# A change to a kernel

A Trainium2 kernel in raw Bass. Each change is traced through the code before it is run; then its result is given, and at the end why.

## The inputs

From the reference program:

~~~python
D_MODEL = 1024
BATCH = 1
SEQ = 1024
DEPTH = 1
DEC_BATCH = 8
DEC_SEQ = 16
PAST_LEN = 2048
CHUNK = 64
Q_BLOCK = 128
HEAD_DIM = 64
N_HEADS_A = 8
N_HEADS_B = 8
WIDTH_A = N_HEADS_A * HEAD_DIM
WIDTH_B = N_HEADS_B * HEAD_DIM
MIX_WIDTH = WIDTH_A + WIDTH_B
IN_DIM = 4 * WIDTH_A + N_HEADS_A + 4 * WIDTH_B
EPS = 1e-6
FORGET_BIAS_INIT = 3.0
kernel_name = "fox_stickbreak_hybrid_stream_step"
_drawn_inputs = setup_inputs
def setup_inputs(seed: int = 0) -> dict:
    key = jax.random.key(seed)
    ks = jax.random.split(key, 16)
    nrm = lambda k, shape: jax.random.normal(k, shape, jnp.float32)
    cache_a = (DEPTH, DEC_BATCH, PAST_LEN, N_HEADS_A, HEAD_DIM)
    cache_b = (DEPTH, DEC_BATCH, PAST_LEN, N_HEADS_B, HEAD_DIM)
    return {
        "x_prompt": nrm(ks[0], (BATCH, SEQ, D_MODEL)),
        "x_sample": nrm(ks[1], (DEC_BATCH, DEC_SEQ, D_MODEL)),
        "cache_fox_k": nrm(ks[2], cache_a),
        "cache_fox_v": nrm(ks[3], cache_a),
        "cache_fox_logf": jax.nn.log_sigmoid(FORGET_BIAS_INIT + nrm(ks[4], (DEPTH, DEC_BATCH, PAST_LEN, N_HEADS_A))),
        "cache_sb_k": nrm(ks[5], cache_b),
        "cache_sb_v": nrm(ks[6], cache_b),
        "norm_g": 1.0 + 0.01 * nrm(ks[7], (DEPTH, D_MODEL)),
        "w_in": nrm(ks[8], (DEPTH, D_MODEL, IN_DIM)) * D_MODEL ** -0.5,
        "b_f": FORGET_BIAS_INIT + 0.1 * nrm(ks[9], (DEPTH, N_HEADS_A)),
        "out_norm_a": 1.0 + 0.01 * nrm(ks[10], (DEPTH, WIDTH_A)),
        "out_norm_b": 1.0 + 0.01 * nrm(ks[11], (DEPTH, WIDTH_B)),
        "w_out": nrm(ks[12], (DEPTH, MIX_WIDTH, D_MODEL)) * MIX_WIDTH ** -0.5,
        "final_norm_g": 1.0 + 0.01 * nrm(ks[13], (D_MODEL,)),
    }
def setup_inputs(seed=0):
    import zlib
    import numpy as np
    out = dict(_drawn_inputs(seed))
    spreads = {}
    factors = {'norm_g': 5.707,
     'out_norm_a': 61.212,
     'out_norm_b': 61.87,
     'final_norm_g': 29.968,
     'cache_fox_logf': 5.071}
    for name, (base, spread) in spreads.items():
        noise = np.random.default_rng([zlib.crc32(name.encode()), seed]).standard_normal(out[name].shape)
        drawn = base * np.exp(spread * noise) if base else spread * noise
        out[name] = __import__('jax').numpy.asarray(drawn.astype(out[name].dtype))
    for name, factor in factors.items():
        out[name] = (out[name] * factor).astype(out[name].dtype)
    return out
~~~

## The kernel

This version passes the check below. Parts that the changes do not touch are left out, as marked.

~~~python
from contextlib import ExitStack
import concourse.bass as bass
from concourse import mybir
F32 = mybir.dt.float32
F32R = mybir.dt.float32r
BF16 = mybir.dt.bfloat16
ALU = mybir.AluOpType
ACT = mybir.ActivationFunctionType
AX = mybir.AxisListType
P = 128
EPS = 1e-6
MASKED = -(2.0 ** 100)
LOWEST = -3.0e38
def build(nc, x_prompt, x_sample, cache_fox_k, cache_fox_v, cache_fox_logf, cache_sb_k, cache_sb_v,
          norm_g, w_in, b_f, out_norm_a, out_norm_b, w_out, final_norm_g,
          y_prompt, y_sample, fk_p, fv_p, ff_p, sk_p, sv_p, fk_s, fv_s, ff_s, sk_s, sv_s, stages=4):
    _, SEQ, D = x_prompt.shape
    _, DB, PAST, H, HD = cache_fox_k.shape
    DS = x_sample.shape[1]
    KD = D // P
    TP = SEQ // P
    T = TP + 1
    TOK = T * P
    W = H * HD
    NPAIR = H // 2
    IN = w_in.shape[2]
    SCALE = HD ** -0.5
    KEYS = PAST + DS
    CH = PAST // 512
    assert (DB * DS, W, KD, TP, CH, H) == (P, 512, 8, 8, 4, 8)
    BLOCK_AT = [0, W, 2 * W, 3 * W + H, 4 * W + H, 5 * W + H, 6 * W + H, 7 * W + H]
    F_AT = 3 * W
    NB = len(BLOCK_AT)
    q_d = nc.dram_tensor("q_scratch", (TOK, 2 * W), F32).ap()
    z_d = nc.dram_tensor("z_scratch", (TOK, 2 * W), F32).ap()
    c_d = nc.dram_tensor("c_scratch", (H, SEQ), F32).ap()
# ... lines 37 to 42 left out
    def rows(ap):
        return ap[0].rearrange("b s h d -> (b s) (h d)")
    fkp, fvp, skp, svp = rows(fk_p), rows(fv_p), rows(sk_p), rows(sv_p)
    fks, fvs, sks, svs = rows(fk_s), rows(fv_s), rows(sk_s), rows(sv_s)
    def block_rows(c, rows, sample):
        kind, g = c % 4, c // 4
        if kind in (0, 3):
            return (z_d if kind else q_d)[rows, g * W:g * W + W]
        at = [[[fkp, fks], [skp, sks]], [[fvp, fvs], [svp, svs]]][kind - 1][g][sample]
        return at if sample else at[rows]
    sems = ExitStack()
    def sem(name):
        return sems.enter_context(nc.semaphore(name))
    def allocator(stack, kind):
        make = nc.sbuf_tensor if kind == "sbuf" else nc.psum_tensor
        return lambda name, shape, dt: stack.enter_context(make(name, shape, dt))
    with sems, ExitStack() as keep:
# ... lines 60 to 78 left out
        m_stat = sb("m_stat", [P, 3, T, 4], F32)
# ... lines 80 to 101 left out
        o_nat = sb_o("o_nat", [P, T, D], F32)
# ... lines 103 to 148 left out
        zt = sb4("zt", [P, 2, D], F32)
# ... lines 150 to 156 left out
        junk = sb4("junk", [P, D], F32)
        four.close()
        bank = allocator(keep, "psum")("bank", [P, 8, 512], F32)
        U, TR = 0, 4
        SC, PTB, PV, MI = 0, 4, 6, 7
        DSC, DNEW, MIX = 4, 6, 7
        def flat(ap):
            return ap.rearrange("p a b -> p (a b)")
# ... lines 165 to 180 left out
        lf_stored, c8_stored = sem("lf_stored"), sem("c8_stored")
        def plain_wait(eng, semaphore, value):
            eng.wait_ge(semaphore, value)
            eng.nop(nofuse=True)
        def x_rows(t):
            return xp_v[t] if t < TP else xs_v
        def sp_project(sp):
            def load_x(t):
                if t >= 2:
                    sp.wait_ge(h_ready, t - 1)
                sp.dma_start(x_in[:, t % 2, :], x_rows(t)).then_inc(x_loaded[t % 2], 16)
            def load_w(c, half):
                if c >= 1:
                    sp.wait_ge(wlo_done, 2 * (c - 1) + half + 1)
                sp.dma_start(w_raw[:, half], w_v[:, half * 4:half * 4 + 4, BLOCK_AT[c]:BLOCK_AT[c] + W]
                             ).then_inc(w_loaded[half], 16)
            def store(c, r, s):
                sp.wait_ge(u_moved, 9 * c + 3 * r + s + 1)
                sample = isinstance(r, int) and 3 * r + s == TP
                sp.dma_start(block_rows(c, bass.ds((3 * r + s) * P, P), sample), u_out[:, s, :]).then_inc(u_stored[s], 16)
            load_x(0)
            sp.dma_start(ng_b[:], norm_g.to_broadcast([P, D])
# ... lines 203 to 241 left out
        def act_project(act):
            def w_split(c, half):
                act.wait_ge(w_loaded[half], 16 * (c + 1))
                if not isinstance(c, int) or c >= 2:
                    act.wait_ge(u_ready, 9 * (c - 1))
                act.activation(w_hi[:, split_parity[0], half * 4:half * 4 + 4, :], w_raw[:, half], ACT.Copy
                               ).then_inc(whi_done, 1)
            split_parity = [0]
            def h_square(t):
                act.wait_ge(x_loaded[t % 2], 16 * (t // 2 + 1))
                if t >= 1:
                    act.wait_ge(htp_ready, 2 * t)
                act.activation(h_nat[:], x_in[:, t % 2, :], ACT.Square, accum_out=stat[:, t:t + 1]).then_inc(sq_done, 1)
            def h_hi(t):
                for b in range(2):
                    act.wait_ge(htp_ready, 2 * t + b + 1)
                    act.activation(hT_hi[:, 4 * b:4 * b + 4, t * P:t * P + P],
                                   bank[:, TR + b, :].rearrange("p (k s) -> p k s", k=4), ACT.Copy
                                   ).then_inc(hhi_done, 1)
            def u_move(c, t):
                act.wait_ge(u_ready, 9 * c + t + 1)
                if not isinstance(c, int) or 9 * c + t >= 3:
                    act.wait_ge(u_stored[t % 3], 16 * (3 * c + t // 3))
                act.activation(u_out[:, t % 3, :], bank[:, U + t % 3, :], ACT.Copy).then_inc(u_moved, 1)
            def block(c, par, split):
                for t in range(T):
                    u_move(c, t)
                    if split and t in (1, 4):
                        split_parity[0] = 1 - par
                        w_split(c + 1, 0 if t == 1 else 1)
# ... lines 272 to 307 left out
            def w_lo_part(c, half, par):
                dve.wait_ge(whi_done, 2 * c + half + 1)
                dve.tensor_tensor(w_lo[:, par, half * 4:half * 4 + 4, :], w_raw[:, half],
                                  w_hi[:, par, half * 4:half * 4 + 4, :].bitcast(F32), ALU.subtract
                                  ).then_inc(wlo_done, 1)
            def h_scale(t):
                dve.wait_ge(sq_done, t + 1)
                dve.tensor_scalar(stat[:, 16 + t:17 + t], stat[:, t:t + 1], 1.0 / D, EPS, ALU.mult, ALU.add
                                  ).then_inc(ms_done, 1)
                dve.wait_ge(rstd_done, t + 1)
                dve.scalar_tensor_tensor(out=h_nat[:], in0=x_in[:, t % 2, :], scalar=stat[:, 32 + t:33 + t],
                                         in1=ng_b[:], op0=ALU.mult, op1=ALU.mult).then_inc(h_ready, 1)
            def h_lo(t):
                for b in range(2):
                    dve.wait_ge(hhi_done, 2 * t + b + 1)
                    dve.tensor_tensor(hT_lo[:, 4 * b:4 * b + 4, t * P:t * P + P],
                                      bank[:, TR + b, :].rearrange("p (k s) -> p k s", k=4),
                                      hT_hi[:, 4 * b:4 * b + 4, t * P:t * P + P].bitcast(F32), ALU.subtract
                                      ).then_inc(hlo_done, 1)
# ... lines 327 to 358 left out
        def pool_project(pool):
            for t in range(T):
                pool.wait_ge(ms_done, t + 1)
                pool.tensor_tensor(stat[:, 32 + t:33 + t], stat[:, 16 + t:17 + t], neghalf[:, 0:1], ALU.pow
                                   ).then_inc(rstd_done, 1)
        def pe_project(pe):
            def h_transpose(t):
                pe.wait_ge(h_ready, t + 1)
                if t >= 1:
                    pe.wait_ge(hlo_done, 2 * t)
                for b in range(2):
                    for k in range(4):
                        mm = pe.transpose(bank[:, TR + b, k * P:k * P + P], h_nat[:, (4 * b + k) * P:(4 * b + k + 1) * P],
                                          ident[:])
                    mm.then_inc(htp_ready, 1)
            def multiply(c, t, par):
                if not isinstance(c, int) or 9 * c + t >= 3:
                    pe.wait_ge(u_moved, 9 * c + t - 2)
                for k in range(KD):
                    for n, (a, b) in enumerate(((hT_hi, w_hi), (hT_hi, w_lo), (hT_lo, w_hi))):
                        mm = pe.matmul(bank[:, U + t % 3, :], a[:, k, t * P:t * P + P], b[:, par, k, :],
                                       start=(k == 0 and n == 0), stop=(k == KD - 1 and n == 2))
                mm.then_inc(u_ready, 1)
            def block(c, par):
                pe.wait_ge(wlo_done, 2 * (c + 1))
                for t in range(T):
                    multiply(c, t, par)
# ... lines 386 to 413 left out
        PREP = [("k", 0, 0), ("k", 0, 1), ("q", 0, 1), ("q", 0, 0), ("k", 1, 0), ("k", 1, 1), ("q", 1, 1), ("q", 1, 0)]
        NU = TP
        TRB = [(TP - u + 1) // 2 for u in range(NU)]
        TRA = [sum(TRB[:u]) for u in range(NU + 1)]
        NTR = TRA[NU]
# ... lines 419 to 431 left out
        def pt_bank(p, u, n, sbg):
            lr = TRA[u] + n
            if sbg:
                return pt_moved_dve, NTR * 2 + NTR * (p - 4) + lr + 1
            return (pt_moved_dve if lr % 2 else pt_moved_act), NTR // 2 * p + lr // 2 + 1
        def sc_view(hh, n):
            return flat(bank[:, SC + 2 * hh:SC + 2 * hh + 2, :])[:, 0:n]
        def sp_prompt(sp):
# ... lines 440 to 444 left out
            def load_twice(dst, src, col, s):
                for hh in range(2):
                    rows_of = src[0:SEQ, bass.ds(col + hh * HD, HD)].rearrange("(t p) d -> p t d", p=P)
                    for half in range(2):
                        sp.dma_start(dst[:, :, hh, half * HD:half * HD + HD], rows_of).then_inc(s, 16)
            def load_qk(p, sbg):
                load_twice(k_nat, skp if sbg else fkp, (p - 4 if sbg else p) * P, k_loaded)
                load_twice(q_nat, q_d, p * P, q_loaded)
            def load_v(p, sbg):
                src = (svp if sbg else fvp)[:, bass.ds((p - 4 if sbg else p) * P, P)]
                sp.dma_start(v_nat[:], src.rearrange("(t p) e -> p t e", p=P)).then_inc(v_loaded, 16)
            load_qk(0, False)
            load_v(0, False)
            def load_c(p):
                row = c_d[bass.ds(2 * p, 2)].rearrange("h s -> (h s)").rearrange("(o n) -> o n", o=1)
                sp.dma_start(flat(c_b), row.to_broadcast([P, 2 * SEQ])).then_inc(cb_loaded, 16)
            load_c(0)
            with nc.allow_non_contiguous_dma(reason="1024 values in all"):
# ... lines 463 to 465 left out
            def next_pair(p, sbg):
                sp.wait_ge(prep_tp, 8 * (p + 1))
                load_qk(p + 1, sbg)
                sp.wait_ge(pv_done, NU * (p + 1))
                load_v(p + 1, sbg)
# ... lines 471 to 484 left out
        def pe_prompt(pe):
# ... lines 486 to 575 left out
            def turn_outputs(p, half):
                pe.wait_ge(ot_moved, 2 * p + half + 1)
                if first_pair(p) and half == 0:
                    pe.wait_ge(sn_moved, 4)
                else:
                    pe.wait_ge(on_done, 2 * p + half)
                for t in range(4):
                    mm = pe.transpose(bank[:, MI, t * P:t * P + P], oT[:, t * P:t * P + P], ident[:])
                mm.then_inc(otr_ready, 1)
# ... lines 585 to 603 left out
            pair(7, True, last=True)
        def wait_unit_free(eng, p, u):
            if u < 2:
                if not first_pair(p):
                    eng.wait_ge(pt_ready, NTR * p)
            else:
                eng.wait_ge(pt_ready, NTR * p + TRA[u - 1])
        def move_pt(eng, p, u, n, sbg):
            i = TP - 1 - u
            lr = TRA[u] + n
            w = 512 if 2 * n + 1 <= i else 256
            eng.wait_ge(pt_ready, NTR * p + lr + 1)
            if n == 0 or not sbg:
                if u > 0 or not first_pair(p):
                    eng.wait_ge(pv_done, NU * p + u)
            return pT[:, n, 0:w], bank[:, PTB + lr % 2, 0:w]
        def act_prompt(act):
            def prep(p):
                for m, (kind, hh, seg) in enumerate(PREP):
                    act.wait_ge(prep_tp, 8 * p + m + 1)
                    if m == 0 and not first_pair(p):
                        act.wait_ge(sc_ready, 16 * p)
                    dst = k_hl if kind == "k" else q_hh
                    act.activation(dst[:, hh, 512 * seg:512 * seg + 512], bank[:, SC + m % 4, :], ACT.Copy
                                   ).then_inc(prep_hi, 1)
            def softmax(p, u):
                n = (TP - u) * P
                if u == 0 and not first_pair(p):
                    act.wait_ge(rinv_done, 2 * p)
                for hh in range(2):
                    act.wait_ge(negmax_ready, 16 * p + 2 * u + hh + 1)
                    x = pr[:, u % 2, hh, 0:n]
                    act.activation(x, x, ACT.Exp, bias=negmax[:, u % 2, hh:hh + 1], scale=SCALE,
                                   accum_out=rowsum[:, TP - 1 - u, hh:hh + 1]).then_inc(pf_ready, 1)
            def sigmoids(p, u):
                n = (TP - u) * P
                wait_unit_free(act, p, u)
                for hh in range(2):
                    act.wait_ge(sc_ready, 16 * p + 2 * u + hh + 1)
                    act.activation(om[:, u % 2, hh, 0:n], sc_view(hh, n), ACT.Sigmoid, scale=-SCALE).then_inc(sig_step, 1)
                    act.activation(pr[:, u % 2, hh, 0:n], sc_view(hh, n), ACT.Sigmoid, scale=SCALE).then_inc(s_moved, 1)
            def move_o(p, half):
                act.wait_ge(pv_done, NU * p + 4 * half + 4)
                if not (first_pair(p) and half == 0):
                    act.wait_ge(otr_ready, 2 * p + half)
                act.activation(oT[:], bank[:, PV, :], ACT.Copy).then_inc(ot_moved, 1)
# ... lines 650 to 669 left out
        def dve_prompt(dve):
# ... lines 671 to 683 left out
            def prep(p):
                for m, (kind, hh, seg) in enumerate(PREP):
                    dve.wait_ge(prep_hi, 8 * p + m + 1)
                    cols = slice(512 * seg, 512 * seg + 512)
                    if kind == "q":
                        dve.tensor_tensor(q_ll[:, hh, cols], bank[:, SC + m % 4, :], q_hh[:, hh, cols].bitcast(F32),
                                          ALU.subtract).then_inc(prep_done, 1)
                    else:
                        dve.tensor_tensor(k_hl[HD:P, hh, cols], bank[HD:P, SC + m % 4, :],
                                          k_hl[HD:P, hh, cols].bitcast(F32), ALU.subtract).then_inc(prep_done, 1)
# ... lines 694 to 707 left out
            def scans(p, u):
                n = (TP - u) * P
                for hh in range(2):
                    dve.wait_ge(s_moved, 16 * p + 2 * u + hh + 1)
                    x = om[:, u % 2, hh, 0:n][:, ::-1]
                    dve.tensor_tensor_scan(x, x, x, 1.0, ALU.mult, ALU.bypass).then_inc(scan_done, 1)
# ... lines 714 to 729 left out
            def pair(p, sbg, last=False):
                for u in range(NU + 1):
                    if u < NU:
                        scans(p, u) if sbg else maxima(p, u)
                    if u >= 1:
                        for n in range(TRB[u - 1]):
                            if sbg or (TRA[u - 1] + n) % 2 == 1:
                                dve.tensor_copy(*move_pt(dve, p, u - 1, n, sbg)).then_inc(pt_moved_dve, 1)
                    if u == 5:
# ... lines 739 to 758 left out
            def pair(p):
                for u in range(NU):
                    n = (TP - u) * P
                    for hh in range(2):
                        pool.wait_ge(scan_done, 16 * (p - 4) + 2 * u + hh + 1)
                        x = pr[:, u % 2, hh, 0:n - 1]
                        pool.tensor_tensor(x, x, om[:, u % 2, hh, 1:n], ALU.mult).then_inc(pb_ready, 1)
# ... lines 766 to 778 left out
        K_IN = [cache_fox_k, cache_sb_k]
        V_IN = [cache_fox_v, cache_sb_v]
        NC1 = CH + 1
        def cache_chunk(cache, b, c):
            return cache[0, bass.ds(b, 1), c * 512:c * 512 + 512].rearrange("o (t p) h d -> p (o t) (h d)", p=P)
        def load_k(sp, n, g, b, c):
            if not (isinstance(n, int) and n == 0):
                sp.wait_ge(kt_ready, 16 * (n - 1) + 4 * c + 4)
            sp.dma_start(k_ring[:, c], cache_chunk(K_IN[g], b, c)).then_inc(kd_loaded[c], 16)
        def sp_decode(sp):
            def load_v(n, g):
                b = n - 8 * g
                for c in range(CH):
                    if isinstance(n, int) and n == 0:
                        if c == 0:
                            sp.wait_ge(chl_ready, 2)
                    else:
                        sp.wait_ge(vd_used, 4 * n - 3 + c)
                    sp.dma_start(v_ring[:, c], cache_chunk(V_IN[g], b, c)).then_inc(vd_loaded[c], 16)
                if not (isinstance(n, int) and n == 0):
                    sp.wait_ge(dpv_done, n)
                sp.dma_start(v_new[:], (svs if g else fvs)[bass.ds(b * DS, DS)]).then_inc(vn_loaded, 16)
            def step(n, gk, gv):
                if gk is not None:
                    for c in range(CH):
                        load_k(sp, n + 1, gk, n + 1 - 8 * gk, c)
                load_v(n, gv)
            step(0, 0, 0)
            with sp.Fori(1, 7) as n:
                step(n, 0, 0)
            step(7, 1, 0)
            with sp.Fori(8, 15) as n:
                step(n, 1, 1)
            step(15, None, 1)
        def decode_steps(eng, logits, outputs):
            logits(0, 0)
            logits(1, 0)
            outputs(0, 0)
            with eng.Fori(2, 8) as n:
                logits(n, 0)
                outputs(n - 1, 0)
            logits(8, 1)
            outputs(7, 0)
            with eng.Fori(9, 16) as n:
                logits(n, 1)
                outputs(n - 1, 1)
            outputs(15, 1)
        def pe_decode(pe):
            def turn_keys(n, c):
                pe.wait_ge(kd_loaded[c], 16 * (n + 1))
                for j in range(NPAIR):
                    if c or not (isinstance(n, int) and n == 0):
                        pe.wait_ge(kt_moved_dve if j % 2 else kt_moved_act, 8 * n + 2 * (c - 1) + j // 2 + 1)
                    for t in range(4):
                        mm = pe.transpose(bank[:, j, t * P:t * P + P], k_ring[:, c, t, j * P:j * P + P], ident[:])
                    mm.then_inc(kt_ready, 1)
            def dot(n, c, g):
                out = bank[:, DSC + c % 2, :] if c < CH else bank[:, DNEW, 0:DS]
                cols = slice(c * 512, c * 512 + 512) if c < CH else slice(PAST, KEYS)
                if c == 0:
                    pe.wait_ge(cur_ready, 3 * n + 3 if g == 0 else 8 + 2 * n + 2)
                    if isinstance(n, int) and n == 0:
                        pe.wait_ge(chl_ready, 2)
                if c < CH:
                    if c >= 2:
                        pe.wait_ge(dsc_moved, NC1 * n + c - 1)
                    elif not (isinstance(n, int) and n == 0):
                        pe.wait_ge(dsc_moved, NC1 * n - 2 + c - 1)
                    pe.wait_ge(kt_moved_act, 8 * n + 2 * c + 2)
# ... lines 848 to 857 left out
            def logits(n, g):
                turn_keys(n, 0)
                turn_keys(n, 1)
                dot(n, 0, g)
                turn_keys(n, 2)
                dot(n, 1, g)
                turn_keys(n, 3)
                for c in range(2, NC1):
                    dot(n, c, g)
            def outputs(m, g):
                pe.wait_ge(dps_ready if g else dpf_ready, m + 1 - 8 * g)
                last = isinstance(m, int) and m == 15
                pe.wait_ge(kt_moved_act, 8 * m + (8 if last else 16))
                pe.wait_ge(kt_moved_dve, 8 * m + (8 if last else 16))
# ... lines 872 to 877 left out
                pe.transpose(bank[0:DS, DNEW, P:2 * P], d_p[:, PAST:KEYS], ident[:]).then_inc(dpt_ready, 1)
                if isinstance(m, int) and m == 0:
                    pe.wait_ge(on_done, 2 * 2 * NPAIR)
                else:
# ... lines 882 to 899 left out
            decode_steps(pe, logits, outputs)
        def key_move(eng, n, c, j):
            eng.wait_ge(kt_ready, 16 * n + 4 * c + j + 1)
            if c >= 2:
                eng.wait_ge(dsc_ready, NC1 * n + c - 1)
            elif not (isinstance(n, int) and n == 0):
                eng.wait_ge(dsc_ready, NC1 * n - 2 + c)
            return kT[:, c % 2, j, :], bank[:, j, :]
        def logit_bank(c):
            return bank[:, DSC + c % 2, :] if c < CH else bank[:, DNEW, 0:DS]
        def logit_cols(c):
            return slice(c * 512, c * 512 + 512) if c < CH else slice(PAST, KEYS)
        def is_first(n):
            return isinstance(n, int) and n == 0
        def act_decode(act):
            act.wait_ge(otr_ready, 4 * NPAIR)
            def keys(n, c):
                for j in (0, 2):
                    act.activation(*key_move(act, n, c, j), ACT.Copy).then_inc(kt_moved_act, 1)
            def sigmoids(n, c):
                act.wait_ge(dsc_ready, NC1 * n + c + 1)
                if c == 0:
                    if isinstance(n, int):
                        act.wait_ge(dpf_ready, 8)
                    else:
                        act.wait_ge(dps_ready, n - 8)
                act.activation(d_om[:, logit_cols(c)], logit_bank(c), ACT.Sigmoid, scale=-SCALE).then_inc(dsig_step, 1)
                act.activation(d_s[:, logit_cols(c)], logit_bank(c), ACT.Sigmoid, scale=SCALE).then_inc(dsc_moved, 1)
            def logits(n, g):
# ... lines 929 to 939 left out
                else:
                    act.wait_ge(dneg_ready, n + 1)
                    if not is_first(n):
                        act.wait_ge(dinv_done, n)
                        act.wait_ge(dpt_ready, NC1 * n)
                    act.activation(d_p[:], d_s[:], ACT.Exp, bias=d_neg[:, 0:1], scale=SCALE, accum_out=d_sum[:]
                                   ).then_inc(dpf_ready, 1)
            decode_steps(act, logits, lambda m, g: None)
        def dve_decode(dve):
# ... lines 949 to 953 left out
            def keys(n, c):
                for j in (1, 3):
                    dve.tensor_copy(*key_move(dve, n, c, j)).then_inc(kt_moved_dve, 1)
            def maxima(n, c):
                if c == 0 and not is_first(n):
                    dve.wait_ge(dpf_ready, n)
                plain_wait(dve, dsc_ready, NC1 * n + c + 1)
                w = 512 if c < CH else DS
                dve.tensor_tensor_reduce(d_s[:, logit_cols(c)], logit_bank(c), zero[:, 0:1].to_broadcast([P, w]),
                                         1.0, LOWEST, ALU.add, ALU.max, d_max[:, c:c + 1]).then_inc(dsc_moved, 1)
# ... lines 964 to 979 left out
            def outputs(m, g):
                if g == 0:
                    dve.wait_ge(dpf_ready, m + 1)
                    if not is_first(m):
                        dve.wait_ge(od_moved, m)
                    dve.reciprocal(d_inv[:], d_sum[:]).then_inc(dinv_done, 1)
                for c in range(NC1):
                    dve.wait_ge(dpt_ready, NC1 * m + c + 1)
                    if c == 0 and not is_first(m):
                        dve.wait_ge(dpv_done, m)
                    if c < CH:
# ... lines 991 to 993 left out
                n = m + 1
                if not isinstance(n, int) or n < 16:
                    if g == 1 or (isinstance(m, int) and m == 7):
                        scan(n)
                dve.wait_ge(dpv_done, m + 1)
                if not is_first(m):
                    dve.wait_ge(dotr_ready, m)
                if g == 0:
# ... lines 1002 to 1006 left out
                for hh in range(2):
                    part = slice(hh * HD, hh * HD + HD)
                    src = bank[part, MIX, P:2 * P].rearrange("p (j h s) -> p j h s", j=NPAIR, h=2)[:, :, hh, :]
                    mv = dve.tensor_copy(oT_s[part, g, :, bass.ds((m - 8 * g) * DS, DS)], src)
                mv.then_inc(dot_moved, 1)
            def scan(n):
                dve.wait_ge(dsc_moved, NC1 * n + NC1)
                x = d_om[:, ::-1]
                dve.tensor_tensor_scan(x, x, x, 1.0, ALU.mult, ALU.bypass).then_inc(dscan_done, 1)
            decode_steps(dve, logits, outputs)
        def pool_decode(pool):
            pool.wait_ge(otr_ready, 4 * NPAIR)
            pool.wait_ge(sn_moved, 4)
            def current(n, g):
                b = n - 8 * g
                if not is_first(n):
                    pool.wait_ge(dsc_ready, NC1 * n)
                pool.tensor_copy(q_cur[:], qs[:, g, bass.ds(b, 1)].rearrange("p o j m -> p (o j) m")).then_inc(cur_ready, 1)
                pool.tensor_copy(kn_cur[:], kns[:, g, :, bass.ds(b * DS, DS)]).then_inc(cur_ready, 1)
                if g == 0:
                    pool.tensor_copy(pick_cur[:], pickf[:, bass.ds(b, 1)].rearrange("p o m -> p (o m)")).then_inc(cur_ready, 1)
            def product(n):
                pool.wait_ge(dscan_done, n - 7)
                pool.wait_ge(dpt_ready, NC1 * n)
                pool.tensor_tensor(d_p[:, 0:KEYS - 1], d_s[:, 0:KEYS - 1], d_om[:, 1:KEYS], ALU.mult).then_inc(dps_ready, 1)
# ... lines 1032 to 1042 left out
        wr_loaded = [sem(f"wr_loaded{c}") for c in range(4)]
        wohi_done, wolo_done = sem("wohi_done"), sem("wolo_done")
        z_loaded, xm_loaded = [sem("z_loaded0"), sem("z_loaded1")], [sem("xm_loaded0"), sem("xm_loaded1")]
        so_ready, so_moved = sem("so_ready"), sem("so_moved")
        msq_done, mms_done, mroot_done = sem("msq_done"), sem("mms_done"), sem("mroot_done")
        sg_done, zg_done, zs_done = sem("sg_done"), sem("zg_done"), sem("zs_done")
        y_ready, ytp_ready, yhi_done, ylo_done = sem("y_ready"), sem("ytp_ready"), sem("yhi_done"), sem("ylo_done")
        m_ready, xo_done, xsq_done, xms_done, xroot_done = (
            sem("m_ready"), sem("xo_done"), sem("xsq_done"), sem("xms_done"), sem("xroot_done"))
        yo_done, y_stored = sem("yo_done"), sem("y_stored")
        w_in_ring = k_ring[:, :, :, :].rearrange("p a b c -> p (a b c)").rearrange("p (k e) -> p k e", k=KD)
        OB = 2
        def sp_merge(sp):
            for c in range(4):
                sp.wait_ge(kt_ready, 16 * 16)
                sp.dma_start(w_in_ring[:, 2 * c:2 * c + 2, :], wo_v[:, 2 * c:2 * c + 2, :]).then_inc(wr_loaded[c], 16)
            sp.wait_ge(dot_moved, 16)
            sp.wait_ge(so_moved, 2)
            sp.dma_start(gn_b[:, 0:W], out_norm_a.to_broadcast([P, W])).then_inc(b_loaded, 16)
            sp.dma_start(gn_b[:, W:D], out_norm_b.to_broadcast([P, W])).then_inc(b_loaded, 16)
            sp.dma_start(fg_b[:], final_norm_g.rearrange("(o d) -> o d", o=1).to_broadcast([P, D])).then_inc(b_loaded, 16)
            def load(t, par):
                if not isinstance(t, int) or t >= 2:
                    sp.wait_ge(y_ready, 2 * (t - 1))
                    sp.wait_ge(xo_done, t - 1)
                sp.dma_start(zt[:, par], z_d[bass.ds(t * P, P)]).then_inc(z_loaded[par], 16)
                src = xs_v if isinstance(t, int) and t == TP else x_prompt[0, bass.ds(t * P, P)]
                sp.dma_start(xt[:, par], src).then_inc(xm_loaded[par], 16)
            def store(t):
                sp.wait_ge(yo_done, t + 1)
                dst = ys_v if isinstance(t, int) and t == TP else y_prompt[0, bass.ds(t * P, P)]
                sp.dma_start(dst, o_nat[:, bass.ds(t, 1)].rearrange("p o d -> p (o d)")).then_inc(y_stored, 16)
            load(0, 0)
            load(1, 1)
            with sp.Fori(1, TP // 2) as t2:
                for par in range(2):
                    load(2 * t2 + par, par)
                    store(2 * t2 + par - 2)
            load(TP, 0)
            for t in range(TP - 2, T):
                store(t)
            sp.wait_ge(y_stored, 16 * T)
        def act_merge(act):
            for c in range(4):
                act.wait_ge(wr_loaded[c], 16)
                if c == 0:
                    act.wait_ge(dps_ready, 8)
                act.activation(wo_hi[:, 2 * c:2 * c + 2, :], w_in_ring[:, 2 * c:2 * c + 2, :], ACT.Copy).then_inc(wohi_done, 1)
            act.wait_ge(so_moved, 2)
            def front(t, par):
                for g in range(2):
                    if not is_first(t) or g:
                        act.wait_ge(msq_done, 2 * t + g)
                    if g == 0 and not is_first(t) and not (isinstance(t, int) and t == 1):
                        act.wait_ge(xsq_done, t - 1)
                    act.activation(junk[:, g * W:g * W + W], o_nat[:, bass.ds(t, 1), g * W:g * W + W].rearrange("p o d -> p (o d)"),
                                   ACT.Square, accum_out=m_stat[:, 0, bass.ds(t, 1), g:g + 1].rearrange("p o d -> p (o d)")
                                   ).then_inc(msq_done, 1)
                act.wait_ge(z_loaded[par], 16 * ((t - par) // 2 + 1) if isinstance(t, int) else half_count(t, par))
                if not is_first(t):
                    act.wait_ge(zs_done, t)
                act.activation(sg[:], zt[:, par], ACT.Sigmoid).then_inc(sg_done, 1)
                for b in range(2):
                    act.wait_ge(ytp_ready, 2 * t + b + 1)
                    if b == 0 and not (isinstance(t, int) and t < 2):
                        act.wait_ge(m_ready, 2 * (t - 1))
                    act.activation(yT_hi[:, par, 4 * b:4 * b + 4, :], bank[:, b, :].rearrange("p (k s) -> p k s", k=4),
                                   ACT.Copy).then_inc(yhi_done, 1)
            def back(t, par):
                act.wait_ge(xo_done, t + 1)
                act.wait_ge(msq_done, 2 * (t + 2) if not (isinstance(t, int) and t == TP) else 2 * T)
                if not is_first(t):
                    act.wait_ge(xsq_done, t)
                act.activation(junk[:], o_nat[:, bass.ds(t, 1)].rearrange("p o d -> p (o d)"), ACT.Square,
                               accum_out=m_stat[:, 0, bass.ds(t, 1), 2:3].rearrange("p o d -> p (o d)")).then_inc(xsq_done, 1)
            merge_order(act, front, back)
        def merge_order(eng, front, back):
            front(0, 0)
            front(1, 1)
            back(0, 0)
            front(2, 0)
            back(1, 1)
            with eng.Fori(1, TP // 2) as t2:
                half[0] = t2
                front(2 * t2 + 1, 1)
                back(2 * t2, 0)
                front(2 * t2 + 2, 0)
                back(2 * t2 + 1, 1)
            back(TP, 0)
        half = [None]
        def half_count(t, par):
            return 16 * (half[0] + (1 if par else 2))
        def loads_of(t, par):
            return 16 * ((t - par) // 2 + 1) if isinstance(t, int) else half_count(t, par)
        def row(ap, t):
            return ap[:, bass.ds(t, 1)].rearrange("p o d -> p (o d)")
        def dve_merge(dve):
            for c in range(4):
                dve.wait_ge(wohi_done, c + 1)
                dve.tensor_tensor(wo_lo[:, 2 * c:2 * c + 2, :], w_in_ring[:, 2 * c:2 * c + 2, :],
                                  wo_hi[:, 2 * c:2 * c + 2, :].bitcast(F32), ALU.subtract).then_inc(wolo_done, 1)
            for g in range(2):
                dve.wait_ge(so_ready, g + 1)
                dve.tensor_copy(o_nat[:, TP, g * W:g * W + W], bank[:, g, :]).then_inc(so_moved, 1)
            def front(t, par):
                dve.wait_ge(msq_done, 2 * t + 2)
                dve.tensor_scalar(row(m_stat[:, 1, :, 0:2], t), row(m_stat[:, 0, :, 0:2], t), 1.0 / W, EPS, ALU.mult, ALU.add
                                  ).then_inc(mms_done, 1)
                dve.wait_ge(mroot_done, t + 1)
                dve.wait_ge(zs_done, t + 1)
                if not is_first(t):
                    dve.wait_ge(ytp_ready, 2 * t)
                for g in range(2):
                    dve.scalar_tensor_tensor(out=yg[:, g * W:g * W + W], in0=row(o_nat[:, :, g * W:g * W + W], t),
                                             scalar=row(m_stat[:, 2, :, g:g + 1], t), in1=zt[:, par, g * W:g * W + W],
                                             op0=ALU.mult, op1=ALU.mult).then_inc(y_ready, 1)
                for b in range(2):
                    dve.wait_ge(yhi_done, 2 * t + b + 1)
                    dve.tensor_tensor(yT_lo[:, par, 4 * b:4 * b + 4, :], bank[:, b, :].rearrange("p (k s) -> p k s", k=4),
                                      yT_hi[:, par, 4 * b:4 * b + 4, :].bitcast(F32), ALU.subtract).then_inc(ylo_done, 1)
            def back(t, par):
                dve.wait_ge(m_ready, 2 * t + 2)
                dve.wait_ge(xm_loaded[par], loads_of(t, par) if isinstance(t, int) else 16 * (half[0] + 1))
                dve.tensor_tensor(row(o_nat, t), flat(bank[:, OB + 2 * par:OB + 2 * par + 2, :]), xt[:, par], ALU.add
                                  ).then_inc(xo_done, 1)
                dve.wait_ge(xsq_done, t + 1)
                dve.tensor_scalar(row(m_stat[:, 1, :, 2:3], t), row(m_stat[:, 0, :, 2:3], t), 1.0 / D, EPS, ALU.mult, ALU.add
                                  ).then_inc(xms_done, 1)
                dve.wait_ge(xroot_done, t + 1)
                dve.scalar_tensor_tensor(out=row(o_nat, t), in0=row(o_nat, t), scalar=row(m_stat[:, 2, :, 2:3], t),
                                         in1=fg_b[:], op0=ALU.mult, op1=ALU.mult).then_inc(yo_done, 1)
            dve.wait_ge(b_loaded, 48)
            merge_order(dve, front, back)
        def pool_merge(pool):
            pool.wait_ge(b_loaded, 48)
            def front(t, par):
                pool.wait_ge(mms_done, t + 1)
                pool.tensor_tensor(row(m_stat[:, 2, :, 0:2], t), row(m_stat[:, 1, :, 0:2], t), neghalf[:, 0:2], ALU.pow
                                   ).then_inc(mroot_done, 1)
                pool.wait_ge(sg_done, t + 1)
                pool.tensor_tensor(zt[:, par], zt[:, par], gn_b[:], ALU.mult).then_inc(zg_done, 1)
                pool.wait_ge(zg_done, t + 1)
                pool.tensor_tensor(zt[:, par], zt[:, par], sg[:], ALU.mult).then_inc(zs_done, 1)
            def back(t, par):
                pool.wait_ge(xms_done, t + 1)
                pool.tensor_tensor(row(m_stat[:, 2, :, 2:3], t), row(m_stat[:, 1, :, 2:3], t), neghalf[:, 0:1], ALU.pow
                                   ).then_inc(xroot_done, 1)
            merge_order(pool, front, back)
        def pe_merge(pe):
            pe.wait_ge(dot_moved, 16)
            for g in range(2):
                for j in range(NPAIR):
                    mm = pe.transpose(bank[:, g, j * P:j * P + P], oT_s[:, g, j, :], ident[:])
                mm.then_inc(so_ready, 1)
            def front(t, par):
                pe.wait_ge(y_ready, 2 * t + 2)
                if is_first(t):
                    pe.wait_ge(so_moved, 2)
                else:
                    pe.wait_ge(ylo_done, 2 * t)
                for b in range(2):
                    for k in range(4):
                        mm = pe.transpose(bank[:, b, k * P:k * P + P], yg[:, (4 * b + k) * P:(4 * b + k) * P + P], ident[:])
                    mm.then_inc(ytp_ready, 1)
            def back(t, par):
                pe.wait_ge(ylo_done, 2 * t + 2)
                if not (isinstance(t, int) and t < 2):
                    pe.wait_ge(xo_done, t - 1)
                if is_first(t):
                    pe.wait_ge(wolo_done, 4)
                for half_ in range(2):
                    cols = slice(half_ * W, half_ * W + W)
                    for k in range(KD):
                        for n, (a, b) in enumerate(((yT_hi, wo_hi), (yT_hi, wo_lo), (yT_lo, wo_hi))):
                            mm = pe.matmul(bank[:, OB + 2 * par + half_, :], a[:, par, k, :], b[:, k, cols],
                                           start=(k == 0 and n == 0), stop=(k == KD - 1 and n == 2))
                    mm.then_inc(m_ready, 1)
            merge_order(pe, front, back)
        block_ = keep.enter_context(nc.Block())
        @block_.gpsimd
        def _(pool):
            pool.memset(ident[:], 0.0).then_inc(pool_step, 1)
            pool.memset(neghalf[:], -0.5).then_inc(pool_step, 1)
            pool.wait_ge(pool_step, 2)
            pool.affine_select(out=ident[:], in_=ident[:], compare_op=ALU.not_equal, fill=1.0, base=0,
                               pattern=[[-1, P]], channel_multiplier=1).then_inc(consts, 1)
            pool.memset(identb[:], 0.0).then_inc(pool_step, 1)
            pool.memset(mask[0][:], 0.0).then_inc(pool_step, 1)
            pool.memset(mask[1][:], 0.0).then_inc(pool_step, 1)
            pool.memset(tselb[:], 0.0).then_inc(pool_step, 1)
            pool.memset(zero[:], 0.0).then_inc(pool_step, 1)
            pool.memset(pickf[:], 0.0).then_inc(pool_step, 1)
            pool.wait_ge(pool_step, 8)
            pool.affine_select(out=identb[:], in_=identb[:], compare_op=ALU.not_equal, fill=1.0, base=0,
                               pattern=[[-1, P]], channel_multiplier=1).then_inc(consts, 1)
            for g in range(2):
                pool.affine_select(out=mask[g][:], in_=mask[g][:], compare_op=ALU.is_ge, fill=MASKED, base=-g,
                                   pattern=[[-1, P]], channel_multiplier=1).then_inc(consts, 1)
            pool.affine_select(out=tselb[:].rearrange("p (h t) -> p h t", h=H), in_=tselb[:].rearrange("p (h t) -> p h t", h=H),
                               compare_op=ALU.not_equal, fill=1.0, base=0, pattern=[[0, H], [-1, DS]],
                               channel_multiplier=1).then_inc(consts, 1)
            pick = pickf[:].rearrange("p b (h t) -> p b h t", h=H)
            for half in range(2):
                pool.affine_select(out=pick, in_=pick, compare_op=ALU.not_equal, fill=1.0, base=-DB * H * half,
                                   pattern=[[-H, DB], [-1, H], [0, DS]], channel_multiplier=1).then_inc(consts, 1)
                pool.wait_ge(consts, 6 + half)
            pool_project(pool)
            if stages >= 2:
                pool.memset(qs[:], 0.0).then_inc(qs_zero, 1)
                pool_prompt(pool)
            if stages >= 3:
                pool_decode(pool)
            if stages >= 4:
                pool_merge(pool)
        @block_.sync
        def _(sp):
            sp_project(sp)
            if stages >= 2:
                sp_prompt(sp)
            if stages >= 3:
                sp_decode(sp)
            if stages >= 4:
                sp_merge(sp)
        @block_.scalar
        def _(act):
            act_project(act)
            if stages >= 2:
                act_prompt(act)
            if stages >= 3:
                act_decode(act)
            if stages >= 4:
                act_merge(act)
        @block_.vector
        def _(dve):
            dve_project(dve)
            if stages >= 2:
                dve_prompt(dve)
            if stages >= 3:
                dve_decode(dve)
            if stages >= 4:
                dve_merge(dve)
        @block_.tensor
        def _(pe):
            pe_project(pe)
            if stages >= 2:
                pe.wait_ge(consts, 7)
                pe_prompt(pe)
            if stages >= 3:
                pe_decode(pe)
            if stages >= 4:
                pe_merge(pe)
_INS = ["x_prompt", "x_sample", "cache_fox_k", "cache_fox_v", "cache_fox_logf", "cache_sb_k", "cache_sb_v",
        "norm_g", "w_in", "b_f", "out_norm_a", "out_norm_b", "w_out", "final_norm_g"]
def kernel(**inputs):
# ... lines 1297 to 1301 left out
    for name in _INS:
        a = np.ascontiguousarray(inputs[name])
        arrays[f"in_{name}"] = a
        args.append(nc.dram_tensor(f"in_{name}", a.shape, mybir.dt.from_np(a.dtype), kind="ExternalInput").ap())
# ... lines 1306 to 1309 left out
    for i, shape in enumerate(shapes):
        args.append(nc.dram_tensor(f"out_{i}", shape, F32, kind="ExternalOutput").ap())
    build(nc, *args)
    r = run_bass_kernel_spmd(nc, [arrays], core_ids=[0])
    return tuple(r.results[0][f"out_{i}"] for i in range(len(shapes)))
~~~

## The check

Each version is built for the chip and then run in the instruction-level simulator with its race detector on. The run must end, and the outputs must be finite and agree with the reference within bounds. A version can fail by a data race, a semaphore race, a deadlock, NaN or inf, wrong values, a read of memory that it has not written, or a refusal by the build. The simulator fills memory that was never written with NaN and refuses most reads of bytes that still belong to an earlier tile. The race detector takes semaphore waits and drains, with what follows from them, as order. Queue order serves between TensorE's matmuls and transposes, except in the row-tile case below; on another engine it does not order a compute instruction's write after an earlier compute instruction's read, whatever the distance. It also counts as data races, when nothing orders them, two engines on one PSUM bank and 32-partition quadrant, reads included; two matmuls from different row tiles of one tiling mode into one bank and quadrant; and two Pool instructions in which different Q7 cores both read or both write the same 16 partitions, the cores being counted from each operand's start partition. A wait on an engine's compute instruction covers its earlier compute instructions. Most reads of SBUF or PSUM bytes last written under another tensor's name are refused, padding included.

## Change 1, to the kernel above

~~~diff
--- before.py
+++ after.py
@@ -1090,15 +1090,14 @@
                 act.activation(wo_hi[:, 2 * c:2 * c + 2, :], w_in_ring[:, 2 * c:2 * c + 2, :], ACT.Copy).then_inc(wohi_done, 1)
             act.wait_ge(so_moved, 2)
             def front(t, par):
+                if not is_first(t):
+                    act.wait_ge(msq_done, 2 * t)
+                if not (isinstance(t, int) and t < 3):
+                    act.wait_ge(xsq_done, t - 2)
                 for g in range(2):
-                    if not is_first(t) or g:
-                        act.wait_ge(msq_done, 2 * t + g)
-                    if g == 0 and not is_first(t) and not (isinstance(t, int) and t == 1):
-                        act.wait_ge(xsq_done, t - 1)
-                    act.activation(junk[:, g * W:g * W + W], o_nat[:, bass.ds(t, 1), g * W:g * W + W].rearrange("p o d -> p (o d)"),
-                                   ACT.Square, accum_out=m_stat[:, 0, bass.ds(t, 1), g:g + 1].rearrange("p o d -> p (o d)")
-                                   ).then_inc(msq_done, 1)
-                act.wait_ge(z_loaded[par], 16 * ((t - par) // 2 + 1) if isinstance(t, int) else half_count(t, par))
+                    act.activation(junk[:, g * W:g * W + W], row(o_nat[:, :, g * W:g * W + W], t), ACT.Square,
+                                   accum_out=row(m_stat[:, 0, :, g:g + 1], t)).then_inc(msq_done, 1)
+                act.wait_ge(z_loaded[par], front_loads(t, par))
                 if not is_first(t):
                     act.wait_ge(zs_done, t)
                 act.activation(sg[:], zt[:, par], ACT.Sigmoid).then_inc(sg_done, 1)
@@ -1110,30 +1109,29 @@
                                    ACT.Copy).then_inc(yhi_done, 1)
             def back(t, par):
                 act.wait_ge(xo_done, t + 1)
-                act.wait_ge(msq_done, 2 * (t + 2) if not (isinstance(t, int) and t == TP) else 2 * T)
-                if not is_first(t):
-                    act.wait_ge(xsq_done, t)
-                act.activation(junk[:], o_nat[:, bass.ds(t, 1)].rearrange("p o d -> p (o d)"), ACT.Square,
-                               accum_out=m_stat[:, 0, bass.ds(t, 1), 2:3].rearrange("p o d -> p (o d)")).then_inc(xsq_done, 1)
+                act.wait_ge(msq_done, min(2 * (t + 3), 2 * T) if isinstance(t, int) else 2 * (t + 3))
+                act.activation(junk[:], row(o_nat, t), ACT.Square, accum_out=row(m_stat[:, 0, :, 2:3], t)
+                               ).then_inc(xsq_done, 1)
             merge_order(act, front, back)
-        def merge_order(eng, front, back):
-            front(0, 0)
-            front(1, 1)
-            back(0, 0)
-            front(2, 0)
-            back(1, 1)
+        def merge_order(eng, front, back, lag=1):
+            def step(t, par):
+                if not isinstance(t, int) or t < T:
+                    front(t, par)
+                if not isinstance(t, int) or t > lag:
+                    back(t - 1 - lag, (par + 1 + lag) % 2)
+            for t in range(3):
+                step(t, t % 2)
             with eng.Fori(1, TP // 2) as t2:
                 half[0] = t2
-                front(2 * t2 + 1, 1)
-                back(2 * t2, 0)
-                front(2 * t2 + 2, 0)
-                back(2 * t2 + 1, 1)
-            back(TP, 0)
+                step(2 * t2 + 1, 1)
+                step(2 * t2 + 2, 0)
+            for t in range(T, T + 1 + lag):
+                step(t, t % 2)
         half = [None]
-        def half_count(t, par):
-            return 16 * (half[0] + (1 if par else 2))
-        def loads_of(t, par):
-            return 16 * ((t - par) // 2 + 1) if isinstance(t, int) else half_count(t, par)
+        def front_loads(t, par):
+            return 16 * (t // 2 + 1) if isinstance(t, int) else 16 * (half[0] + (1 if par else 2))
+        def back_loads(t, par):
+            return 16 * (t // 2 + 1) if isinstance(t, int) else 16 * (half[0] + (0 if par else 1))
         def row(ap, t):
             return ap[:, bass.ds(t, 1)].rearrange("p o d -> p (o d)")
         def dve_merge(dve):
@@ -1162,7 +1160,7 @@
                                       yT_hi[:, par, 4 * b:4 * b + 4, :].bitcast(F32), ALU.subtract).then_inc(ylo_done, 1)
             def back(t, par):
                 dve.wait_ge(m_ready, 2 * t + 2)
-                dve.wait_ge(xm_loaded[par], loads_of(t, par) if isinstance(t, int) else 16 * (half[0] + 1))
+                dve.wait_ge(xm_loaded[par], back_loads(t, par))
                 dve.tensor_tensor(row(o_nat, t), flat(bank[:, OB + 2 * par:OB + 2 * par + 2, :]), xt[:, par], ALU.add
                                   ).then_inc(xo_done, 1)
                 dve.wait_ge(xsq_done, t + 1)
@@ -1217,7 +1215,7 @@
                             mm = pe.matmul(bank[:, OB + 2 * par + half_, :], a[:, par, k, :], b[:, k, cols],
                                            start=(k == 0 and n == 0), stop=(k == KD - 1 and n == 2))
                     mm.then_inc(m_ready, 1)
-            merge_order(pe, front, back)
+            merge_order(pe, front, back, lag=0)
         block_ = keep.enter_context(nc.Block())
         @block_.gpsimd
         def _(pool):
~~~

### Trace

1. The diff, hunk by hunk.
- `act_merge` front: the two waits move ahead of the `g` loop. The g = 1 wait `msq_done, 2 * t + g` disappears, and the `xsq_done` wait becomes `t - 2` for t >= 3. The operands are rewritten through `row`, and `z_loaded` uses `front_loads`.
- `act_merge` back: the `msq_done` count becomes `min(2 * (t + 3), 2 * T)`. The `xsq_done, t` wait is removed. Operands are `junk`, `o_nat`, `m_stat`.
- `merge_order`: it takes `lag=1` and a `step` helper, which alters the order of front and back.
- `half_count` and `loads_of` become `front_loads` and `back_loads`.
- `dve_merge` back: the `xm_loaded[par]` count is `back_loads`.
- `pe_merge`: it calls `merge_order` with `lag=0`.
- `sp_merge` is not in the diff.

2. The new order, by hand. T is 9 and TP is 8.
With lag 1, `range(3)` gives front 0; front 1 (1 > 1 is false); front 2, back 0 with parity (0+1+1)%2 = 0. At t2 = 1: front 3, back 1 (parity 1), front 4, back 2 (parity 0). At t2 = 3: front 7, back 5, front 8, back 6. The tail is step 9, back 7 parity 1, then step 10, back 8 parity 0.
With lag 0: front 0; front 1, back 0; front 2, back 1 (parity 1). The loop gives front 3, back 2, front 4, back 3, up to front 8, back 7, and the tail is back 8 parity 0. That is the old order. Every front and back occurs once with the right parity.

3. Do the load counts fit?
`z_loaded[0]` reaches 16, 32, 48, 64, 80 from tiles 0, 2, 4, 6, 8. Front 2 asks 16*(2//2+1) = 32. In the loop at t2 = 1, front 3 asks 32 on parity 1 (tiles 1 and 3), and front 4 asks 48. For `back_loads` at t2 = 1, back 1 asks 16 on parity 1 and back 2 asks 32 on parity 0. At t2 = 3, back 5 asks 48 and back 6 asks 64. Tail back 7 asks 64 and back 8 asks 80. All match the loads of those tiles.

4. Does dropping the g = 1 wait let two ScalarE writes collide?
g = 0 writes `junk[:, 0:W]` and column 0 of `m_stat`; g = 1 writes `junk[:, W:2W]` and column 1. The bytes are disjoint. Against the previous front, `msq_done, 2 * t` orders both halves. Against the last back before front t, which is back t-3, `xsq_done, t - 2` is exactly its count. Front 3 asks 1, after back 0. Closed.

5. Does ScalarE back still order its `junk` write?
Fronts 0 to t+2 precede back t, which makes 2(t+3) squares: 6 for back 0, 18 for back 6, capped at 18 after that. Against back t-1, for 1 <= t <= 6, front t+2 waited for `xsq_done` >= t. Backs 7 and 8 have no front between them and the previous back. `act.wait_ge(xo_done, t + 1)` with t = 7 needs VectorE's back 7, issued after its back 6 passed `dve.wait_ge(xsq_done, t + 1)`, that is 7. The order follows through VectorE; back 8 is the same with 8. Closed.

6. Are the rewritten operands the same?
`row(m_stat[:, 0, :, g:g + 1], t)` is [P, 1] at the same address as before, and `row(o_nat[:, :, g * W:g * W + W], t)` is the form that `dve_merge` uses. `row` is defined before the block bodies call `act_merge`. No buffer is new and no space grows.

7. Does the untouched load queue tolerate back 0 moving behind front 2?
`sp_merge` issues load 0 and load 1 freely, then at t2 = 1 enters `load(2 * t2 + par, par)` with t = 2. It runs `sp.wait_ge(y_ready, 2 * (t - 1))`, which is 2, and `sp.wait_ge(xo_done, t - 1)`, which is 1. Both stand before `sp.dma_start(zt[:, par], ...)`.
The first is met by VectorE's front 0, which makes two `y_ready` increments. The second has one source, `.then_inc(xo_done, 1)` in `dve_merge`'s back. Its first increment is back 0, now placed after front 2 on VectorE.

8. Can VectorE pass front 2 without load 2?
Front 2 does `dve.wait_ge(zs_done, t + 1)`, that is 3. `zs_done` increments only in Pool's front, once per tile, so 3 needs Pool's front 2. That waits `pool.wait_ge(sg_done, t + 1)`, again 3, so it needs ScalarE's front 2 sigmoid. ScalarE there waits `z_loaded[par]` for 32. Only load 0 has contributed 16 on parity 0, and the second 16 is tile 2's DMA, held on SP behind `xo_done` >= 1.
The ring is: SP load 2 needs VectorE back 0; VectorE back 0 stands behind VectorE front 2; front 2 needs Pool front 2; that needs ScalarE front 2; that needs SP load 2. No other increment of `z_loaded[0]`, `sg_done`, `zs_done` or `xo_done` is printed.

9. Did the old order avoid this ring?
It put back 0 before front 2. Back 0 needed `m_ready` 2 from TensorE's back 0, `xm_loaded[0]` 16 from load 0 and then the square, none of which needs load 2. The old count of 1 was therefore reachable, and moving back 0 closes the ring.

10. Does TensorE reach its part?
With lag 0 its back 0 follows front 1 and needs `ylo_done` 2 and `wolo_done` 4, both available. It raises `m_ready` to 2 and later 4, then waits in front 2 for `y_ready` 6, which never comes. Bank reuse in fronts 0 and 1 is held by `ylo_done, 2 * t`, so no access before the stall loses its order.

11. Left-out lines of the projection, prompt and decode stages are untouched, and nothing printed of those stages raises the merge semaphores. Steps 3 to 6 close. Steps 7 and 8 leave a cycle of four queues at tile 2, certain on every schedule, with no race found before it. The forecast is that the run never gets past load 2 of the merge stage and ends as a deadlock.

Verdict before the run: it deadlocks (chance of passing: 2 in 100).

### Result

The version deadlocked.

~~~text
DeadlockException: Deadlock detected!
simulate(): machine quiescent with 8 timeline(s) still parked — deadlock:
  Core 0: ACT waits for SP, SP waits for DVE, DVE waits for PL, PL waits for ACT.
  The program has branches, so an instruction said to be still to come may never run.
  Core 0: ACT is stuck at I-2366 (EventSemaphore, just before kernel.py:1103): z_loaded0 (Sem205) is 16 and must be >= 32. SP I-1166 (DMACopy, kernel.py:1068) would add 16, but comes 1 instruction after I-8958, where SP is stuck; 1 more instruction would add to it.
  Core 0: SP is stuck at I-8958 (FusedRegOps, just before kernel.py:1068): xo_done (Sem222) is 0 and must be >= 1. DVE I-3893 (TensorTensor, kernel.py:1164) would add 1, but comes 6 instructions after I-3884, where DVE is stuck; 4 more instructions would add to it.
  Core 0: DVE is stuck at I-3884 (EventSemaphore, just before kernel.py:1154): zs_done (Sem216) is 2 and must be >= 3. PL I-274 (TensorTensor, kernel.py:1183) would add 1, but comes 1 instruction after I-272, where PL is stuck; 2 more instructions would add to it.
  Core 0: PL is stuck at I-272 (TensorTensor, kernel.py:1181): sg_done (Sem214) is 2 and must be >= 3. ACT I-2367 (Activation, kernel.py:1103) would add 1, but comes 1 instruction after I-2366, where ACT is stuck; 2 more instructions would add to it.
  Core 0: PE is stuck at I-8613 (EventSemaphore, just before kernel.py:1203): y_ready (Sem217) is 4 and must be >= 6. DVE I-3885 (TensorScalarPtr, kernel.py:1154) would add 1, but comes 1 i
~~~

## Why change 1 failed

Another version passed the same check. Against the failing version:

~~~diff
--- before.py
+++ after.py
@@ -1061,24 +1061,30 @@
             sp.dma_start(gn_b[:, 0:W], out_norm_a.to_broadcast([P, W])).then_inc(b_loaded, 16)
             sp.dma_start(gn_b[:, W:D], out_norm_b.to_broadcast([P, W])).then_inc(b_loaded, 16)
             sp.dma_start(fg_b[:], final_norm_g.rearrange("(o d) -> o d", o=1).to_broadcast([P, D])).then_inc(b_loaded, 16)
-            def load(t, par):
+            def load_z(t, par):
                 if not isinstance(t, int) or t >= 2:
                     sp.wait_ge(y_ready, 2 * (t - 1))
+                sp.dma_start(zt[:, par], z_d[bass.ds(t * P, P)]).then_inc(z_loaded[par], 16)
+            def load_x(t, par):
+                if not isinstance(t, int) or t >= 2:
                     sp.wait_ge(xo_done, t - 1)
-                sp.dma_start(zt[:, par], z_d[bass.ds(t * P, P)]).then_inc(z_loaded[par], 16)
                 src = xs_v if isinstance(t, int) and t == TP else x_prompt[0, bass.ds(t * P, P)]
                 sp.dma_start(xt[:, par], src).then_inc(xm_loaded[par], 16)
             def store(t):
                 sp.wait_ge(yo_done, t + 1)
                 dst = ys_v if isinstance(t, int) and t == TP else y_prompt[0, bass.ds(t * P, P)]
                 sp.dma_start(dst, o_nat[:, bass.ds(t, 1)].rearrange("p o d -> p (o d)")).then_inc(y_stored, 16)
-            load(0, 0)
-            load(1, 1)
+            load_z(0, 0)
+            load_z(1, 1)
+            load_x(0, 0)
+            load_x(1, 1)
+            load_z(2, 0)
             with sp.Fori(1, TP // 2) as t2:
                 for par in range(2):
-                    load(2 * t2 + par, par)
+                    load_z(2 * t2 + par + 1, 1 - par)
+                    load_x(2 * t2 + par, par)
                     store(2 * t2 + par - 2)
-            load(TP, 0)
+            load_x(TP, 0)
             for t in range(TP - 2, T):
                 store(t)
             sp.wait_ge(y_stored, 16 * T)
~~~

`merge_order` with `lag=1` places back 0 after front 2 on ScalarE, VectorE and Pool. The old SP `load` still held both tile-2 DMAs behind `sp.wait_ge(xo_done, t - 1)`, a count of 1 that only VectorE's back 0 supplies. VectorE's front 2 stands before it and needs `zs_done` 3 from Pool. Pool needs `sg_done` 3 from ScalarE, and ScalarE needs `z_loaded0` 32, whose second 16 is that held DMA. The message shows these counts stuck at 0, 2, 2 and 16. TensorE is a bystander, stuck at `y_ready` 4 of 6.

In the passing kernel back 0 came before front 2 and needed nothing of tile 2, so the same SP wait was reachable.

The repair cures it. `load_z` waits only for `y_ready`, which covers VectorE's last read of `zt`; the `xo_done` wait stays in `load_x`, where it protects `xt`. `load_z(2, 0)` before the loop and `load_z(2 * t2 + par + 1, 1 - par)` ahead of `load_x` and `store` fetch the next `zt` before SP waits on a back.

The deciding rule comes from code and message: each queue stops at its own wait, and every increment lies behind another stopped wait. The Trainium skill's page "Debugging Trainium Hangs" lists an unsatisfiable set of semaphore waits as a cause of hangs, so a chip would hang too (not run).

The trace in hindsight. The forecast was right. Steps 7 and 8 decided it: the message prints the same four queues and the same counts 32, 1, 3 and 3. Step 10 has two slips that do not touch the verdict. "It raises `m_ready` to 2 and later 4, then waits in front 2" is false: with lag 0 TensorE runs front 1, back 0, front 2, so `m_ready` is 2 at the stall, and 4 needs back 1, which follows front 2. "Bank reuse in fronts 0 and 1 is held by `ylo_done, 2 * t`" is false for front 0, which waits `so_moved, 2`. The result bears out step 10's `y_ready` 6. It does not test step 5, since no back ran on ScalarE, nor step 4 beyond the squares of front 2, which stand before the stuck wait; the repaired version keeps that code and passed. Nothing decisive rested on left-out lines.

To carry over. When a software pipeline moves its back stage later by one tile, recheck the untouched load queue: a load that the next front needs must not wait, in the same queue, on a back that now follows that front.
